# A change to a kernel

A Trainium2 kernel in raw Bass. Each change is traced through the code before it is run; then its result is given, and at the end why.

## The inputs

From the reference program:

~~~python
D_MODEL = 1024
BATCH = 1
SEQ = 512
DEPTH = 2
N_A_LAYERS = DEPTH // 2
N_B_LAYERS = DEPTH - N_A_LAYERS
GLA_HEADS = 4
GLA_DK = D_MODEL // 2 // GLA_HEADS
GLA_DV = D_MODEL // GLA_HEADS
GLA_GATE_RANK = 16
GLA_GATE_NORM = 16.0
GLA_CHUNK = 64
FOX_HEADS = 16
FOX_DH = D_MODEL // FOX_HEADS
FOX_BLOCK = 128
N_EXPERTS = 16
N_GROUPS = 4
EXPERTS_PER_GROUP = N_EXPERTS // N_GROUPS
TOP_K = 2
D_EXPERT = D_MODEL // 2
ALPHA = float((2 * DEPTH) ** 0.25)
BETA = float((8 * DEPTH) ** -0.25)
LN_EPS = 1e-5
RMS_EPS = 1e-6
kernel_name = "yoco_gla_fox_grouped_moe_deepnorm"
_drawn_inputs = setup_inputs
def setup_inputs(seed: int = 0) -> dict:
    key = jax.random.key(seed)
    ks = jax.random.split(key, 24)
    def nrm(k, shape, scale):
        return jax.random.normal(k, shape, jnp.float32) * scale
    HK = GLA_HEADS * GLA_DK
    HV = GLA_HEADS * GLA_DV
    FD = FOX_HEADS * FOX_DH
    s_in = D_MODEL ** -0.5
    x = nrm(ks[0], (BATCH, SEQ, D_MODEL), 1.0)
    gla_w_in = jnp.concatenate([
        nrm(ks[1], (N_A_LAYERS, D_MODEL, 2 * HK), s_in),
        nrm(ks[2], (N_A_LAYERS, D_MODEL, HV), s_in * BETA),
        nrm(ks[3], (N_A_LAYERS, D_MODEL, HV + GLA_GATE_RANK), s_in),
    ], axis=-1)
    gla_w_gk = nrm(ks[4], (N_A_LAYERS, GLA_GATE_RANK, HK), GLA_GATE_RANK ** -0.5)
    gla_b_gk = nrm(ks[5], (N_A_LAYERS, HK), 0.1)
    gla_norm_g = 1.0 + nrm(ks[6], (N_A_LAYERS, GLA_DV), 0.02)
    gla_w_out = nrm(ks[7], (N_A_LAYERS, HV, D_MODEL), (HV ** -0.5) * BETA)
    kv_w = jnp.concatenate([
        nrm(ks[8], (D_MODEL, FD), s_in),
        nrm(ks[9], (D_MODEL, FD), s_in * BETA),
        nrm(ks[10], (D_MODEL, FOX_HEADS), s_in),
    ], axis=-1)
    forget_bias = jax.random.uniform(ks[11], (FOX_HEADS,), jnp.float32, minval=1.0, maxval=4.0)
    fox_w_qg = nrm(ks[12], (N_B_LAYERS, D_MODEL, 2 * FD), s_in)
    fox_w_out = nrm(ks[13], (N_B_LAYERS, FD, D_MODEL), (FD ** -0.5) * BETA)
    router_w = nrm(ks[14], (D_MODEL, N_EXPERTS), s_in)
    router_bias = nrm(ks[15], (N_EXPERTS,), 0.01)
    moe_w_gate = nrm(ks[16], (DEPTH, N_EXPERTS, D_MODEL, D_EXPERT), s_in)
    moe_w_up = nrm(ks[17], (DEPTH, N_EXPERTS, D_MODEL, D_EXPERT), s_in)
    moe_w_down = nrm(ks[18], (DEPTH, N_EXPERTS, D_EXPERT, D_MODEL), (D_EXPERT ** -0.5) * BETA)
    ln_g = 1.0 + nrm(ks[19], (DEPTH, 2, D_MODEL), 0.02)
    ln_b = nrm(ks[20], (DEPTH, 2, D_MODEL), 0.02)
    return {"x": x, "gla_w_in": gla_w_in, "gla_w_gk": gla_w_gk, "gla_b_gk": gla_b_gk,
            "gla_norm_g": gla_norm_g, "gla_w_out": gla_w_out, "kv_w": kv_w,
            "forget_bias": forget_bias, "fox_w_qg": fox_w_qg, "fox_w_out": fox_w_out,
            "router_w": router_w, "router_bias": router_bias, "moe_w_gate": moe_w_gate,
            "moe_w_up": moe_w_up, "moe_w_down": moe_w_down, "ln_g": ln_g, "ln_b": ln_b}
def setup_inputs(seed=0):
    import zlib
    import numpy as np
    out = dict(_drawn_inputs(seed))
    spreads = {}
    factors = {'gla_norm_g': 2.938}
    for name, (base, spread) in spreads.items():
        noise = np.random.default_rng([zlib.crc32(name.encode()), seed]).standard_normal(out[name].shape)
        drawn = base * np.exp(spread * noise) if base else spread * noise
        out[name] = __import__('jax').numpy.asarray(drawn.astype(out[name].dtype))
    for name, factor in factors.items():
        out[name] = (out[name] * factor).astype(out[name].dtype)
    return out
~~~

## The kernel

This version passes the check below. Parts that the changes do not touch are left out, as marked.

~~~python
from contextlib import ExitStack
import concourse.bass as bass
from concourse import mybir
F32 = mybir.dt.float32
F32R = mybir.dt.float32r
BF16 = mybir.dt.bfloat16
I32 = mybir.dt.int32
U32 = mybir.dt.uint32
ALU = mybir.AluOpType
ACT = mybir.ActivationFunctionType
AX = mybir.AxisListType
P = 128
BANK = 512
class Steps:
    def __init__(self, sem):
        self.sem, self.n = sem, 0
    def mark(self, ins):
        self.n += 1
        ins.then_inc(self.sem, 1)
    def settle(self, eng):
        eng.wait_ge(self.sem, self.n)
def yoco_trunk(nc, x, gla_w_in, gla_w_gk, gla_b_gk, gla_norm_g, gla_w_out, kv_w, forget_bias, fox_w_qg,
               fox_w_out, router_w, router_bias, moe_w_gate, moe_w_up, moe_w_down, ln_g, ln_b, out):
    _, S, D = x.shape
    DEPTH, E, _, DE = moe_w_gate.shape
    RANK, HK = gla_w_gk.shape[1:]
    DV = gla_norm_g.shape[1]
    HV = gla_w_out.shape[1]
    H_A = HV // DV
    DK = HK // H_A
    H_B = forget_bias.shape[0]
    DH = fox_w_out.shape[1] // H_B
    CH = 64
    GROUPS = 4
    EPG = E // GROUPS
    T = S // P
    K = D // P
    KE = DE // P
    CPT = P // CH
    ALPHA = float((2 * DEPTH) ** 0.25)
    LN_EPS, RMS_EPS, GATE_NORM = 1e-5, 1e-6, 16.0
    BIG = float(4 * S)
    NEG = -1e37
    LOW = -3e38
    assert DEPTH == 2 and T == 4 and K == 8 and DK == P and S == BANK and DE == BANK and DH == 64
    h_rows = nc.dram_tensor("h_rows", [S, D], F32).ap()
    cum_rows = nc.dram_tensor("cum_rows", [2, 16, S], F32).ap()
    y_rows = nc.dram_tensor("y_rows", [2 * S, D], F32).ap()
    RING, PAIRED = 6, 5
    CHUNKS = 4
    GLA_PIECES = 8
    FOX_PIECES = 10
    MOE_PIECES = 3 * E
    gla0, fox0 = 0, GLA_PIECES
    BODY = 4
# ... lines 56 to 65 left out
    def mix_piece(n):
        L, p = (0, n) if n < fox0 else (1, n - fox0)
        return L, p, 2 * p % PAIRED, (2 * p + 1) % PAIRED
    def released_for(n, high):
        L, p, lo_slot, hi_slot = mix_piece(n)
        turn = p + high - 2
        if p + high >= 2 + (not high):
            return before_mix[L] + turn
        if L == 0:
            return 0
        return before_mix[1] - (3 if (hi_slot if high else lo_slot) < 3 else 0)
    ctx = ExitStack()
    with ctx:
        def sb(name, shape, dt=F32):
            return ctx.enter_context(nc.sbuf_tensor(name, shape, dt))
        def sem(name):
            return ctx.enter_context(nc.semaphore(name))
# ... lines 83 to 85 left out
        H = sb("resid", [P, T, D])
# ... lines 87 to 119 left out
        ps = ctx.enter_context(nc.psum_tensor("ps", [P, 8, BANK], F32))
        def at(off, *dims):
            n = 1
            for d in dims:
                n *= d
            v = arena[:, off:off + n]
            if len(dims) == 2:
                v = v.rearrange("p (a b) -> p a b", a=dims[0])
            if len(dims) == 3:
                v = v.rearrange("p (a b c) -> p a b c", a=dims[0], b=dims[1])
            return v
# ... lines 131 to 159 left out
        info = spare[:, 3 * BANK:3 * BANK + T * (E + 3) * 4].rearrange("p (t e c) -> p t e c", t=T, c=4)
        ysum = at(2048, 2, 2 * D)
        rt = [at(14656 + 64 * n, T, E) for n in range(12)]
        rs = [at(14656 + 64 * 12 + 16 * n, T, GROUPS) for n in range(8)]
# ... lines 164 to 185 left out
        lnp_loaded = sem("lnp_loaded")
        ln_stats, ln_rstd, ln_bias, ln_norm, ln_scaled, ln_ready = (
            sem(n) for n in ("ln_stats", "ln_rstd", "ln_bias", "ln_norm", "ln_scaled", "ln_ready"))
        h_stored = sem("h_stored")
        counted = sem("counted")
# ... lines 191 to 200 left out
        c_copy, c_rank, c_hot, c_tbl, c_idx, c_gat, c_xt, c_xe, c_gu, c_silu, c_hid, c_ht, c_he, c_y, c_ya, c_yd, c_sca = (
            sem("cold_" + n) for n in ("copy", "rank", "hot", "tbl", "idx", "gathered", "xt", "xt_ev", "gate_up", "silu",
                                       "hid", "ht", "ht_ev", "y", "y_act", "y_dve", "scattered"))
        y_loaded = [sem("y_loaded0"), sem("y_loaded1")]
        fl_done, fl_z, fl_abs, fl_ln, f_ready, cum_done, cum_ev, cum_stored = (
            sem(n) for n in ("fl_done", "fl_z", "fl_abs", "fl_ln", "f_ready", "cum_done", "cum_ev", "cum_stored"))
# ... lines 207 to 210 left out
        SCORE_BANKS = (0, 1, 6, 7)
        KV_BANKS = (4, 2)
        units = []
        def plan(kind, piece, block, engine):
            units.append((kind, piece, block, engine))
# ... lines 216 to 222 left out
        U_GLA_TAIL = len(units)
# ... lines 224 to 229 left out
        U_FOX = len(units)
# ... lines 231 to 233 left out
        U_QUARTERS = len(units)
# ... lines 235 to 239 left out
        U_FOX_TAIL = len(units)
# ... lines 241 to 246 left out
        U_END = len(units)
        def taken(u):
            e = units[u][3]
            return (ev_act if e == "act" else ev_dve), sum(1 for x_ in units[:u + 1] if x_[3] == e)
        tails = [(U_GLA_TAIL, mix, gate_a, ACT.Silu), (U_FOX_TAIL, o_b, gate_b, ACT.Sigmoid)]
        TP_X, TP_MIX, TP_RT, TP_L0 = 0, [1, 4], [2, 5], 3
        def split_chunk(n, q):
            _, _, lo_slot, hi_slot = mix_piece(n)
            c = slice(q * (K * BANK // CHUNKS), (q + 1) * (K * BANK // CHUNKS))
            return ring[:, lo_slot, c], ring_r[:, hi_slot, c], ring_r[:, lo_slot, c]
        block = ctx.enter_context(nc.Block())
        @block.sync
        def _(sp):
            for t in range(T):
                sp.dma_start(H[:, t, :], x[0, t * P:(t + 1) * P, :]).then_inc(x_loaded[t], 16)
            def load(slot, src):
                dst = ring[:, slot, :].rearrange("p (k n) -> p k n", k=src.shape[1])
                sp.dma_start(dst, src).then_inc(w_loaded[slot], 16)
            def cols(w, c):
                return w[:, c * BANK:(c + 1) * BANK].rearrange("(k p) n -> p k n", p=P)
            def straight(n0, srcs):
                for m, src in enumerate(srcs):
                    n = n0 + m
                    if n == 1:
                        sp.wait_ge(par_loaded, 16 * 8)
                    if n == fox0 + 2:
                        for done in y_loaded:
                            sp.wait_ge(done, 32)
                    if released_for(n, False):
                        sp.wait_ge(w_free, released_for(n, False))
                    load(mix_piece(n)[2], src)
            def experts(L):
                sp.wait_ge(w_free, before_moe[L])
                with sp.Fori(0, E // BODY) as i:
                    for j in range(BODY):
                        e = i * BODY + j
                        for m, w in enumerate((moe_w_gate, moe_w_up, moe_w_down)):
                            n = 3 * j + m
                            src = w[L][bass.ds(e, 1), :, :].rearrange("e (k p) f -> p (e k) f", p=P)
                            if n == 3:
                                sp.wait_ge(gathered[1], 16 * (9 * L + 1))
                            sp.wait_ge(w_free, i * (3 * BODY) + before_moe[L] + n - RING + 1)
                            load(n % RING, src)
# ... lines 290 to 296 left out
        def _(pool):
# ... lines 298 to 300 left out
            def const(ins):
                n_const[0] += 1
                ins.then_inc(consts, 1)
            def settle():
                pool.wait_ge(consts, n_const[0])
# ... lines 306 to 323 left out
            const(pool.affine_select(out=causal[:, :], in_=causal[:, :], compare_op=ALU.is_ge, fill=NEG,
                                     base=0, pattern=[[-1, P]], channel_multiplier=1))
            const(pool.affine_select(out=chunk_sums[:, 0:P], in_=chunk_sums[:, 0:P], compare_op=ALU.is_ge,
                                     fill=0.0, base=0, pattern=[[1, P]], channel_multiplier=-1))
            const(pool.affine_select(out=chunk_sums[:, P:2 * P], in_=chunk_sums[:, P:2 * P],
                                     compare_op=ALU.is_gt, fill=0.0, base=0, pattern=[[-1, P]],
                                     channel_multiplier=1))
            settle()
            const(pool.affine_select(out=chunk_sums[:, CH:P], in_=chunk_sums[:, CH:P], compare_op=ALU.is_ge,
                                     fill=0.0, base=-CH, pattern=[[0, P - CH]], channel_multiplier=1))
            const(pool.affine_select(out=chunk_sums[:, P:P + CH], in_=chunk_sums[:, P:P + CH],
                                     compare_op=ALU.is_gt, fill=0.0, base=CH, pattern=[[0, CH]],
                                     channel_multiplier=-1))
            def inverse_deviation(N, t):
                pool.wait_ge(ln_stats, N * T + t + 1)
                pool.tensor_tensor(ln_r[:, t, 1:2], ln_r[:, t, 0:1], half[:, 0:1], ALU.pow).then_inc(ln_rstd, 1)
            def layer_norm_rows(N):
                for s in range(T + 1):
                    if s < T:
                        inverse_deviation(N, s)
                    if s >= 1:
                        pool.wait_ge(ln_ready, N * T + s)
                        pool.dma_start(h_rows[(s - 1) * P:s * P, :], H[:, s - 1, :]).then_inc(h_stored, 16)
            def layer_norm_shift(N):
                for s in range(T + 2):
                    if s < T:
                        inverse_deviation(N, s)
                    if s >= 2:
                        t = s - 2
                        pool.wait_ge(ln_scaled, (N // 2) * T + t + 1)
                        pool.wait_ge(lnp_loaded, 32 * (N + 1))
                        pool.tensor_tensor(H[:, t, :], H[:, t, :], ln_p[:, 1, :], ALU.add).then_inc(ln_ready, 1)
            def load_ln(N):
                L, which = divmod(N, 2)
                for m, w in enumerate((ln_g, ln_b)):
                    pool.dma_start(ln_p[:, m, :], w[L, which:which + 1, :].to_broadcast([P, D])
                                   ).then_inc(lnp_loaded, 16)
            def gather(dst, rows, done):
                pool.sem_inc(moves, 1)
                pool.indirect_dma_start(out=dst, out_offset=None, in_=h_rows,
                                        in_offset=bass.IndirectOffsetOnAxis(ap=rows, axis=0),
                                        bounds_check=last_row[0], oob_is_err=False).then_inc(done, 16)
            def scatter(src, rows, done):
                pool.sem_inc(moves, 1)
                pool.indirect_dma_start(out=y_rows, out_offset=bass.IndirectOffsetOnAxis(ap=rows, axis=0),
                                        in_=src, in_offset=None,
                                        bounds_check=last_row[1], oob_is_err=False).then_inc(done, 16)
            def experts(L):
                TB, XT, EX, SC = 19 * L, 17 * L + 1, 16 * L + 1, 8 * L + 1
                if L == 0:
                    for dst, done in ((yb[0:1, 0, 0:P], scattered[0]), (yb[0:1, 1, 0:P], scattered[1]),
                                      (cyb[0:1, 0:P], c_sca)):
                        pool.dma_start(dst, x[0, 0:1, 0:P]).then_inc(done, 16)
                for n in range(2):
                    pool.memset(xg[:, n, :], 0.0).then_inc(pads_clear, 1)
                pool.memset(cxg, 0.0).then_inc(pads_clear, 1)
                pool.wait_ge(pads_clear, 3 * (L + 1))
                pool.wait_ge(h_stored, 64 * (L + 1))
                for e in range(2):
                    pool.wait_ge(tbl_ev, 2 * (TB + e + 1))
                    gather(xg[:, e, :], tokv[:, e, 0:1], gathered[e])
                pool.wait_ge(counted, L + 1)
                with pool.Fori(0, E // BODY) as i:
                    for j in range(BODY):
                        e = i * BODY + j
                        n = pool.value_load(counts[0:1, bass.ds(e, 1)], min_val=0, max_val=S)
                        pool.wait_ge(tbl_ev, (e + TB + 3) * 2)
                        pool.wait_ge(xt_done, (e + XT + 1) * 2)
                        gather(xg[:, j % 2, :], tokv[:, (j + 2) % 4, 0:1], gathered[j % 2])
                        pool.wait_ge(y_act, e + EX + 1)
                        pool.wait_ge(y_dve, e + EX + 1)
                        scatter(yb[:, j % 2, :], tokv[:, j % 4, 1:2], scattered[j % 2])
                        with pool.If(n > P):
                            before = pool.value_load(parts[0:1, bass.ds(e, 1)], min_val=0, max_val=6 * E + 1)
                            with pool.Fori(0, 3) as m:
                                c = before + m
                                pool.wait_ge(c_sca, c * 16)
                                pool.wait_ge(c_idx, (c + 1) * 2)
                                gather(cxg, cold_rows[:, 0:1], c_gat)
                                pool.wait_ge(c_ya, c + 1)
                                pool.wait_ge(c_yd, c + 1)
                                scatter(cyb, cold_rows[:, 1:2], c_sca)
                            pool.wait_ge(c_sca, (before + 3) * 16)
                            pool.nop()
                        with pool.Else():
                            pool.nop()
                        pool.nop()
                for n in range(2):
                    pool.wait_ge(gathered[n], 16 * 9 * (L + 1))
                    pool.wait_ge(scattered[n], 16 * (SC + 8))
                y_by_choice = y_rows.rearrange("(c t p) d -> t p c d", c=2, p=P)
                for t in range(T):
                    if t >= 2:
                        pool.wait_ge(ln_stats, (2 * L + 1) * T + t - 1)
                    pool.dma_start(ysum[:, t % 2, :].rearrange("p (c d) -> p c d", c=2),
                                   y_by_choice[t]).then_inc(y_loaded[t % 2], 16)
            pool.wait_ge(sq_done, T * H_A)
            pool.wait_ge(rms_in, 1)
            pool.tensor_tensor(rms, ssq, half[:, 0:T * H_A], ALU.pow).then_inc(rms_out, 1)
            pool.wait_ge(normed, 1)
            load_ln(0)
            layer_norm_rows(0)
            load_ln(1)
            experts(0)
            layer_norm_shift(1)
            pool.wait_ge(ln_ready, 2 * T)
            for buf in (qa, ka):
                pool.memset(buf[DH:DH + 2, :, :, :], 1.0).then_inc(one_rows, 1)
            pool.wait_ge(one_rows, 2)
            pool.wait_ge(cum_ev, 2)
            pool.dma_start(cum_rows.rearrange("a h s -> h a s"), cumT[0:H_B, :, :]).then_inc(cum_stored, 16)
            pool.wait_ge(cum_stored, 16)
            for c in range(4):
                if c >= 2:
                    pool.wait_ge(pv_done, 16 * (c - 1))
                for buf, row, src in ((qa, DH + 1, 0), (ka, DH, 1)):
                    pool.dma_start(buf[row:row + 1, c % 2, :, :], cum_rows[src:src + 1, 4 * c:4 * c + 4, :]
                                   ).then_inc(cum_put[c % 2], 16)
            pool.wait_ge(pv_ev, 64)
# ... lines 443 to 452 left out
        def _(pe):
            def transpose_tile(turn, t, src):
                for kk in range(2):
                    if 4 * turn + t:
                        pe.wait_ge(tp_dve, 2 * (4 * turn + t) - 1 + kk)
                    for j in range(4):
                        mm = pe.transpose(ps[:, kk, j * P:(j + 1) * P],
                                          src[:, t, (4 * kk + j) * P:(4 * kk + j + 1) * P], ident[:, :])
                    mm.then_inc(tp_done, 1)
            def products(o, left, right, k):
                pe.matmul(o, left[0], right[0], start=k == 0, stop=False)
                pe.matmul(o, left[0], right[1], start=False, stop=False)
                return pe.matmul(o, left[1], right[0], start=False, stop=k == K - 1)
            def hT_block(k, cols):
                return hT_hi[:, k, cols], hT_lo[:, k, cols]
            def unit(u, frees=0):
# ... lines 469 to 476 left out
                for k in range(K):
                    if first and k % (K // CHUNKS) == 0:
                        pe.wait_ge(w_low, CHUNKS * piece + k // (K // CHUNKS) + 1)
                    if kind in ("qa", "ka", "qb", "kb"):
# ... lines 481 to 489 left out
            def marker(frees):
                pe.matmul(ps[:, 7, BANK - 2:BANK], ident[:, :], ident[:, 0:2], start=True, stop=True
                          ).then_inc(w_free, frees)
            def narrow(t, w):
                n = 2 * w.shape[3]
                for k in range(K):
                    for m, part in enumerate(hT_block(k, slice(t * P, (t + 1) * P))):
                        mm = pe.matmul(ps[:, 6, t * n:(t + 1) * n], part,
                                       w[:, k, :, :].rearrange("p a n -> p (a n)"),
                                       start=k == 0 and m == 0, stop=k == K - 1 and m == 1)
                return mm
            def tail(L):
# ... lines 502 to 522 left out
            def router(L):
                pe.wait_ge(rt_picked, L + 1)
                for t in range(T):
                    for s in range(t + 1):
                        pe.matmul(ps[:, 6, t * E:(t + 1) * E], (upto_b if s == t else ones_b)[:, :], picked_b[:, s, :],
                                  start=s == 0, stop=s == t)
                for s in range(T):
                    mm = pe.matmul(ps[:, 6, T * E:(T + 1) * E], ones_b[:, :], picked_b[:, s, :],
                                   start=s == 0, stop=s == T - 1)
                mm.then_inc(rt_ranks, 1)
            def experts(L):
                TB, XT, EX = 19 * L, 17 * L + 1, 16 * L + 1
# ... lines 535 to 538 left out
                def table(e, hots):
                    for s in range(T):
                        mm = pe.matmul(ps[:, 7, 0:4], hots[:, s * P:(s + 1) * P],
                                       info[:, s, bass.ds(e, 1), :].rearrange("p e c -> p (e c)")
                                       if not isinstance(e, int) else info[:, s, e, :],
                                       start=s == 0, stop=s == T - 1)
                    return mm
                def turn_rows(src, done):
                    for kk in range(2):
                        for j in range(4):
                            mm = pe.transpose(ps[:, kk, j * P:(j + 1) * P],
                                              src[:, (4 * kk + j) * P:(4 * kk + j + 1) * P], ident[:, :])
                        mm.then_inc(done, 1)
                def w_of(n, k):
                    return ring[:, n % RING, :].rearrange("p (k n) -> p k n", k=k)
                def gate_up(xT, n, bank):
                    for k in range(K):
                        mm = pe.matmul(ps[:, bank, :], xT[:, k * P:(k + 1) * P], w_of(n, K)[:, k, :],
                                       start=k == 0, stop=k == K - 1)
                    return mm
                def down(n, rest=None):
                    w = w_of(n, KE)
                    for b in range(2):
                        for k in range(KE):
                            if rest is not None and b == 0 and k == 1:
                                pe.wait_ge(ht_ev, rest)
                            mm = pe.matmul(ps[:, 4 + b, :], hidT[:, k * P:(k + 1) * P],
                                           w[:, k, b * BANK:(b + 1) * BANK], start=k == 0, stop=k == KE - 1)
                    return mm
                def turn_hidden():
                    for k in range(KE):
                        mm = pe.transpose(ps[:, 6, k * P:(k + 1) * P], hid[:, k * P:(k + 1) * P], ident[:, :])
                    return mm
# ... lines 572 to 585 left out
                        def piece(n):
                            pe.wait_ge(w_loaded[n % RING], i * (16 * 3 * BODY // RING)
                                       + 16 * (slot_base[L][n % RING] + n // RING + 1))
# ... lines 589 to 645 left out
            for f in range(H_A):
                unit(f, frees=1 if f == H_A - 1 else 0)
            pe.wait_ge(gr_ev, 2)
            for t in range(T):
                if t >= 1:
                    pe.wait_ge(z_abs, t)
                pe.matmul(ps[:, 6, :], gr_in[:, t * P:(t + 1) * P], wgk, start=True, stop=True).then_inc(z_done, 1)
            for u in range(H_A, 2 * H_A):
                unit(u, frees=1 if u == 2 * H_A - 1 else 0)
            for u in range(2 * H_A, U_GLA_TAIL):
                unit(u, frees=1 if u % T == T - 1 else 0)
            def decay_sums(h):
                pe.wait_ge(gk_ready, T) if h == 0 else pe.wait_ge(bc_exp, 6 * h)
                for t in range(T):
                    mm = pe.matmul(ps[:, t // 2, (t % 2) * 2 * P:(t % 2 + 1) * 2 * P],
                                   gk[:, t, h * DK:(h + 1) * DK], chunk_sums[:, :], start=True, stop=True)
                    if t % 2:
                        mm.then_inc(bc_done, 1)
            for s in (ev_act, ev_dve):
                pe.wait_ge(s, sum(1 for x_ in units[:U_GLA_TAIL] if x_[3] == ("act" if s is ev_act else "dve")))
            decay_sums(0)
            for h in range(H_A):
                b = h % 2
                pe.wait_ge(decayed, 3 * (h + 1))
                if h:
                    pe.wait_ge(kt_ev, h)
                for t in range(T):
                    mm = pe.transpose(ps[:, 2, t * P:(t + 1) * P], k_end[:, b, t * P:(t + 1) * P], ident[:, :])
                mm.then_inc(kt_done, 1)
                if h:
                    pe.wait_ge(att_ev, h)
                for t in range(T):
                    mm = pe.matmul(ps[:, 3, t * P:(t + 1) * P], k_inv[:, b, t * P:(t + 1) * P],
                                   q_a[:, h, t * P:(t + 1) * P], start=True, stop=True)
                mm.then_inc(att_done, 1)
                if h + 1 < H_A:
                    decay_sums(h + 1)
                pe.wait_ge(kt_ev, h + 1)
                for t in range(T):
                    if t == 1:
                        pe.wait_ge(att_ev, h + 1)
                    elif 2 * h + t >= 2:
                        pe.wait_ge(st_done, 7 * h + 2 * t - 2 if t else 7 * h - 1)
                    for c in range(CPT if t < T - 1 else 1):
                        mm = pe.matmul(ps[:, KV_BANKS[t % 2] + c, 0:DV],
                                       k_tok[c * CH:(c + 1) * CH, t, :],
                                       mix[c * CH:(c + 1) * CH, t, h * DV:(h + 1) * DV], start=True, stop=True)
                    mm.then_inc(kv_done, 1)
                pe.wait_ge(att_ev, h + 1)
                for t in range(T):
                    if 4 * h + t >= 2:
                        pe.wait_ge(o_ev, 4 * h + t - 1)
                    pe.wait_ge(st_done, 7 * h + 2 * t + 1)
                    bank = ps[:, 6 + t % 2, 0:DV]
                    mm = pe.matmul(bank, att[:, t, :], mix[:, t, h * DV:(h + 1) * DV], start=True, stop=False,
                                   skip_group_check=True)
                    for c in range(CPT):
                        n = CPT * t + c
                        if n:
                            mm = pe.matmul(ps[c * CH:(c + 1) * CH, 6 + t % 2, 0:DV],
# ... lines 706 to 712 left out
            for s in range(T + 1):
                if s < T:
                    pe.wait_ge(ln_ready, T + s + 1)
                    transpose_tile(TP_L0, s, H)
                if s >= 1:
                    pe.wait_ge(tp_dve, 2 * (4 * TP_L0 + s))
                    mm = narrow(s - 1, gkf)
                    if s == T:
# ... lines 721 to 732 left out
            for c in range(4):
                for m in range(4):
                    last = c % 2 == 1 and m in (1, 3)
                    unit(U_QUARTERS + 4 * c + m, frees=1 if last else 0)
                b = c % 2
# ... lines 738 to 740 left out
                def scores(r):
                    g, (s, i) = 16 * c + r, divmod(r, T)
                    if g >= 4:
                        pe.wait_ge(p_done, g - 3)
                    pe.matmul(ps[:, SCORE_BANKS[g % 4], 0:(i + 1) * P], qa[0:DH + 2, b, s, i * P:(i + 1) * P],
                              ka[0:DH + 2, b, s, 0:(i + 1) * P], start=True, stop=True).then_inc(sc_done, 1)
                def turn(r):
                    g, i = 16 * c + r, r % T
                    pe.wait_ge(p_done, g + 1)
                    if g >= 2:
                        pe.wait_ge(pt_ev, g - 1)
                    for n in range(i + 1):
                        mm = pe.transpose(ps[:, 2 + g % 2, n * P:(n + 1) * P], prob[:, g % 2, n * P:(n + 1) * P],
                                          ident[:, :])
                    mm.then_inc(pt_done, 1)
                def values(r):
                    g, (s, i) = 16 * c + r, divmod(r, T)
                    hd = 4 * c + s
                    pe.wait_ge(pt_ev, g + 1)
                    if g >= 2:
                        pe.wait_ge(pv_ev, g - 1)
                    for n in range(i + 1):
                        mm = pe.matmul(ps[:, 4 + g % 2, 0:DH], prob_t[:, g % 2, n * P:(n + 1) * P],
                                       v_b[:, n, hd * DH:(hd + 1) * DH], start=n == 0, stop=n == i)
                    mm.then_inc(pv_done, 1)
# ... lines 766 to 777 left out
        def _(act):
# ... lines 779 to 791 left out
            def split_narrow(m):
                act.wait_ge(par_loaded, 16 * 8)
                if m == 2:
                    act.wait_ge(gr_done, 1)
                act.copy((gkf, rw, gkf)[m][:, :, 0, :], raw[m]).then_inc(par_high, 1)
            def split(n, chunks=range(CHUNKS)):
                L, p, lo_slot, _ = mix_piece(n)
                for q in chunks:
                    if q == 0:
                        act.wait_ge(w_loaded[lo_slot], 16 * landed[n])
                        if released_for(n, True):
                            act.wait_ge(w_free, released_for(n, True))
                    w, high, _ = split_chunk(n, q)
                    act.copy(high, w).then_inc(w_high, 1)
            def take_tile(turn, t):
                for kk in range(2):
                    act.wait_ge(tp_done, 8 * turn + 2 * t + kk + 1)
                    act.copy(hT_hi[:, 4 * kk:4 * kk + 4, t * P:(t + 1) * P],
                             ps[:, kk, :].rearrange("p (k n) -> p k n", k=4)).then_inc(tp_act, 1)
            def take(u):
# ... lines 812 to 822 left out
                elif kind == "qb":
                    c, f = blk
                    if f == 0 and c >= 2:
                        act.wait_ge(pv_done, 16 * (c - 1))
                    own.mark(act.mul(qa[0:DH, c % 2, 2 * f, :], ps[0:DH, 2 + u % 4, :], float(DH) ** -0.5))
                    ins = act.mul(qa[0:DH, c % 2, 2 * f + 1, :], ps[DH:P, 2 + u % 4, :], float(DH) ** -0.5)
                ins.then_inc(ev_act, 1)
            def tail(L):
                u0, _, gate, func = tails[L]
                out_piece = units[u0 + 8][1]
                def gate_unit(m):
                    u = u0 + m
                    act.wait_ge(proj_done, u + 1)
                    if m >= 2:
                        act.wait_ge(gated, 8 * L + m - 1)
                    act.activation(gate[:, m % 2, :], ps[:, 2 + u % 4, :], func).then_inc(ev_act, 1)
# ... lines 839 to 841 left out
                for s in range(T + 1):
                    if s < T:
                        gate_unit(T + s)
                    if s >= 1:
                        take_tile(TP_MIX[L], s - 1)
                split(out_piece + 1)
                for s in range(T + 1):
                    if s >= 1:
                        take_tile(TP_RT[L], s - 1)
                    if s < T:
                        normalise(2 * L, s)
            def normalise(N, t):
                act.wait_ge(ln_bias, N * T + t + 1)
                act.activation(H[:, t, :], H[:, t, :], ACT.Identity, bias=ln_r[:, t, 2:3],
                               scale=ln_r[:, t, 1:2]).then_inc(ln_norm, 1)
            def router(L):
                act.wait_ge(rt_in, L + 1)
                act.activation(rt[1], rt[0], ACT.Exp).then_inc(rt_exp, 1)
            def experts(L):
                XT, EX = 17 * L + 1, 16 * L + 1
                if L == 0:
                    for s, n in ((xt_ev, 2), (silu_done, 1), (y_act, 1), (c_xe, 2), (c_silu, 1), (c_ya, 1)):
                        act.sem_inc(s, n)
                def take_rows(dst, at_done, base):
                    for kk in range(2):
                        act.wait_ge(at_done, base + kk + 1)
                        yield act.copy(dst[:, kk * BANK:(kk + 1) * BANK], ps[:, kk, :])
                act.wait_ge(counted, L + 1)
                for ins in take_rows(xgT[:, 0, :], xt_done, 2 * XT):
                    ins.then_inc(xt_ev, 1)
                with act.Fori(0, E // BODY) as i:
                    for j in range(BODY):
                        e = i * BODY + j
                        n_rows = act.value_load(counts[0:1, bass.ds(e, 1)], min_val=0, max_val=S)
                        act.wait_ge(gate_mm, e + EX + 1)
                        act.wait_ge(hid_done, e + EX)
                        act.activation(silu, ps[:, 2, :], ACT.Silu).then_inc(silu_done, 1)
                        for ins in take_rows(xgT[:, (j + 1) % 2, :], xt_done, (e + XT + 1) * 2):
                            ins.then_inc(xt_ev, 1)
                        act.wait_ge(y_mm, e + EX + 1)
                        act.wait_ge(scattered[j % 2], (i * 2 + 8 * L + 1 + j // 2) * 16)
                        act.copy(yb[:, j % 2, 0:BANK], ps[:, 4, :]).then_inc(y_act, 1)
                        with act.If(n_rows > P):
                            before = act.value_load(parts[0:1, bass.ds(e, 1)], min_val=0, max_val=6 * E + 1)
                            with act.Fori(0, 3) as m:
                                c = before + m
                                for ins in take_rows(cxgT, c_xt, c * 2):
                                    ins.then_inc(c_xe, 1)
                                act.wait_ge(c_gu, c + 1)
                                act.wait_ge(hid_done, e + EX + 1)
                                act.wait_ge(c_hid, c)
                                act.activation(silu, ps[:, 2, :], ACT.Silu).then_inc(c_silu, 1)
                                act.wait_ge(c_y, c + 1)
                                act.wait_ge(c_sca, c * 16)
                                act.copy(cyb[:, 0:BANK], ps[:, 4, :]).then_inc(c_ya, 1)
                        with act.Else():
                            act.nop()
                        act.nop()
            for t in range(T):
                take_tile(TP_X, t)
            split_narrow(0)
            split_narrow(1)
# ... lines 904 to 916 left out
            for t in range(T):
                own.settle(act)
                act.activation(z_t[:, t, :], z_t[:, t, :], ACT.Ln, bias=1.0).then_inc(z_ln, 1)
            split(gla0 + 3)
            for u in range(2 * H_A, 2 * H_A + T):
# ... lines 922 to 925 left out
            def exps(h):
                b = h % 2
                for m in range(2):
                    act.wait_ge(bc_done, 2 * h + m + 1)
                    if h >= 2 and m == 0:
                        act.wait_ge(o_ev, 4 * (h - 1))
                    src = ps[:, m, :].rearrange("p (t c n) -> p t c n", t=2, c=2)
                    cols = slice(m * 2 * P, (m + 1) * 2 * P)
                    for dst, part, sign in ((e_bc, 0, 1.0), (k_inv, 0, -1.0), (k_end, 1, 1.0)):
                        act.activation(dst[:, b, cols].rearrange("p (t n) -> p t n", t=2), src[:, :, part, :],
                                       ACT.Exp, scale=sign).then_inc(bc_exp, 1)
            exps(0)
            for h in range(H_A):
                if h + 1 < H_A:
                    exps(h + 1)
                split(gla0 + 5, range(h, h + 1))
                for t in range(T):
                    act.wait_ge(o_ev, 4 * h + t + 1)
                    if 4 * h + t:
                        act.wait_ge(sq_done, 4 * h + t)
                    act.activation(squares, mix[:, t, h * DV:(h + 1) * DV], ACT.Square,
                                   accum_out=ssq[:, t * H_A + h:t * H_A + h + 1]).then_inc(sq_done, 1)
            tail(0)
            router(0)
            experts(0)
            split(fox0)
            split(fox0 + 1)
            for s in range(T + 2):
                if s < T:
                    normalise(1, s)
                if s >= 2:
                    take_tile(TP_L0, s - 2)
            act.wait_ge(fl_z, 1)
            own.mark(act.activation(f_tmp, f_tmp, ACT.Abs))
            own.settle(act)
            own.mark(act.activation(f_tmp, f_tmp, ACT.Exp, scale=-1.0))
            own.settle(act)
            act.activation(f_tmp, f_tmp, ACT.Ln, bias=1.0).then_inc(fl_ln, 1)
            for p in range(2):
                for t in range(T):
                    take(U_FOX + T * p + t)
                split(fox0 + 2 + p)
            for c in range(4):
                for m in range(4):
                    take(U_QUARTERS + 4 * c + m)
                for r in range(16):
                    if c % 2 and r % 2 == 0:
                        q = r // 2
                        split(fox0 + 4 + c - 1 + q // CHUNKS, range(q % CHUNKS, q % CHUNKS + 1))
                    g, i = 16 * c + r, r % T
                    act.wait_ge(sc_max, g + 1)
                    if g >= 2:
                        act.wait_ge(pt_done, g - 1)
                    if g == 0:
                        act.wait_ge(cum_stored, 16)
                    act.activation(prob[:, g % 2, 0:(i + 1) * P], ps[:, SCORE_BANKS[g % 4], 0:(i + 1) * P], ACT.Exp,
                                   bias=nmax[:, g:g + 1], accum_out=rsum[:, g:g + 1]).then_inc(p_done, 1)
            tail(1)
            router(1)
# ... lines 985 to 988 left out
        def _(dve):
            own = Steps(dve_step)
            def do(ins):
                own.mark(ins)
                own.settle(dve)
            def split_narrow(m):
                w = (gkf, rw, gkf)[m]
                dve.wait_ge(par_high, m + 1)
                dve.tensor_tensor(w[:, :, 1, :], narrow_raw[:, m, :].rearrange("p (k n) -> p k n", k=K),
                                  w[:, :, 0, :].bitcast(F32), ALU.subtract).then_inc(par_low, 1)
            def split(n, chunks=range(CHUNKS)):
                for q in chunks:
                    dve.wait_ge(w_high, CHUNKS * n + q + 1)
                    w, high, low = split_chunk(n, q)
                    dve.tensor_tensor(low, w, high.bitcast(F32), ALU.subtract).then_inc(w_low, 1)
            def take_tile(turn, t):
                for kk in range(2):
                    dve.wait_ge(tp_act, 2 * (4 * turn + t) + kk + 1)
                    block = slice(4 * kk, 4 * kk + 4), slice(t * P, (t + 1) * P)
                    dve.tensor_tensor(hT_lo[:, block[0], block[1]], ps[:, kk, :].rearrange("p (k n) -> p k n", k=4),
                                      hT_hi[:, block[0], block[1]].bitcast(F32), ALU.subtract).then_inc(tp_dve, 1)
            def take(u):
# ... lines 1011 to 1021 left out
                elif kind == "kb":
                    c, f = blk
                    if f == 0 and c >= 2:
                        dve.wait_ge(pv_done, 16 * (c - 1))
                    own.mark(dve.tensor_copy(ka[0:DH, c % 2, 2 * f, :], ps[0:DH, 2 + u % 4, :]))
                    ins = dve.tensor_copy(ka[0:DH, c % 2, 2 * f + 1, :], ps[DH:P, 2 + u % 4, :])
                ins.then_inc(ev_dve, 1)
            def statistics(N, t):
                for p in range(2):
                    own.mark(dve.bn_stats(ln_bn[:, t, p, :], H[:, t, p * BANK:(p + 1) * BANK]))
                own.settle(dve)
                do(dve.bn_aggr(ln_mv[:, t, :], ln_bn[:, t, :, :].rearrange("p a b -> p (a b)")))
                dve.tensor_scalar(ln_r[:, t, 0:1], ln_mv[:, t, 1:2], LN_EPS, None, ALU.add).then_inc(ln_stats, 1)
            def bias(N, t):
                dve.wait_ge(ln_rstd, N * T + t + 1)
                dve.scalar_tensor_tensor(out=ln_r[:, t, 2:3], in0=ln_mv[:, t, 0:1], scalar=-1.0,
                                         in1=ln_r[:, t, 1:2], op0=ALU.mult, op1=ALU.mult).then_inc(ln_bias, 1)
            def gain(N, t):
                dve.wait_ge(ln_norm, N * T + t + 1)
                dve.wait_ge(lnp_loaded, 32 * (N + 1))
                return dve.tensor_tensor(H[:, t, :], H[:, t, :], ln_p[:, 0, :], ALU.mult)
            def tail(L):
                u0, src, gate, _ = tails[L]
                out_piece = units[u0 + 8][1]
                def gate_heads(m):
                    p, t = units[u0 + m][2]
                    dve.wait_ge(*taken(u0 + m))
                    v = src[:, t, p * BANK:(p + 1) * BANK]
                    dve.tensor_tensor(v, v, gate[:, m % 2, :], ALU.mult).then_inc(gated, 1)
# ... lines 1051 to 1053 left out
                for s in range(T + 1):
                    if s < T:
                        gate_heads(T + s)
                    if s >= 1:
                        take_tile(TP_MIX[L], s - 1)
                split(out_piece + 1)
                def add(t):
                    for p in range(2):
                        u = u0 + 8 + 2 * t + p
                        dve.wait_ge(proj_done, u + 1)
                        hp = H[:, t, p * BANK:(p + 1) * BANK]
                        dve.scalar_tensor_tensor(out=hp, in0=hp, scalar=ALPHA, in1=ps[:, 2 + u % 4, :],
                                                 op0=ALU.mult, op1=ALU.add).then_inc(ev_dve, 1)
                    dve.wait_ge(*taken(u0 + 8 + 2 * t + 1))
                for s in range(T + 1):
                    if s < T:
                        add(s)
                        statistics(2 * L, s)
                        bias(2 * L, s)
                        do(gain(2 * L, s))
                        dve.tensor_tensor(H[:, s, :], H[:, s, :], ln_p[:, 1, :], ALU.add).then_inc(ln_ready, 1)
                    if s >= 1:
                        take_tile(TP_RT[L], s - 1)
            def router(L):
                def over_e(v):
                    return v.unsqueeze(2).to_broadcast([P, T, E])
                def each_t(v, n):
                    return v.unsqueeze(1).to_broadcast([P, T, n])
# ... lines 1082 to 1105 left out
                def first_largest(v, iota, n, hit, key, most, low):
                    def wide(a):
                        return a.unsqueeze(2).to_broadcast([P, T, n])
                    do(dve.tensor_reduce(most, v, AX.X, ALU.max))
                    do(dve.tensor_tensor(hit, v, wide(most), ALU.is_equal))
                    do(dve.tensor_scalar(hit, hit, -float(n), None, ALU.mult))
                    do(dve.tensor_tensor(key, hit, each_t(iota, n), ALU.add))
                    do(dve.tensor_reduce(low, key, AX.X, ALU.min))
                    do(dve.tensor_tensor(hit, key, wide(low), ALU.is_equal))
# ... lines 1115 to 1164 left out
            def experts(L):
                TB, EX, SC = 19 * L, 16 * L + 1, 8 * L + 1
# ... lines 1167 to 1170 left out
                def take_table(rows, gate, done):
                    dve.tensor_scalar(rows, ps[:, 7, 0:2], BIG, None, ALU.add).then_inc(done, 1)
                    dve.tensor_reduce(gate, ps[:, 7, 2:4], AX.X, ALU.add).then_inc(done, 1)
                def hidden(gate):
                    return dve.scalar_tensor_tensor(out=hid, in0=silu, scalar=gate, in1=ps[:, 3, :],
                                                    op0=ALU.mult, op1=ALU.mult)
# ... lines 1177 to 1221 left out
                                                  cold_rank[:, s:s + 1], None, ALU.is_equal).then_inc(c_hot, 1)
                                dve.wait_ge(c_tbl, c + 1)
                                dve.wait_ge(c_sca, c * 16)
                                take_table(cold_rows[:, :], cold_gate[:, :], c_idx)
                                dve.wait_ge(c_silu, c + 1)
                                dve.wait_ge(c_idx, (c + 1) * 2)
                                hidden(cold_gate[:, 0:1]).then_inc(c_hid, 1)
                                dve.wait_ge(c_ht, c + 1)
                                dve.tensor_copy(hidT, ps[:, 6, :]).then_inc(c_he, 1)
                                dve.wait_ge(c_y, c + 1)
                                dve.tensor_copy(cyb[:, BANK:2 * BANK], ps[:, 5, :]).then_inc(c_yd, 1)
                        with dve.Else():
                            dve.nop()
                        dve.nop()
                def add(t):
                    dve.wait_ge(y_loaded[t % 2], 16 * (2 * L + t // 2 + 1))
                    do(dve.scalar_tensor_tensor(out=H[:, t, :], in0=H[:, t, :], scalar=ALPHA,
                                                in1=ysum[:, t % 2, 0:D], op0=ALU.mult, op1=ALU.add))
                    do(dve.tensor_tensor(H[:, t, :], H[:, t, :], ysum[:, t % 2, D:2 * D], ALU.add))
                if L == 0:
                    split(fox0)
                    split(fox0 + 1)
                N = 2 * L + 1
                for s in range(T + 3):
                    if s < T:
                        add(s)
                        statistics(N, s)
                    if 1 <= s <= T:
                        bias(N, s - 1)
                    if 2 <= s <= T + 1:
                        gain(N, s - 2).then_inc(ln_scaled, 1)
                    if s >= 3 and L == 0:
                        take_tile(TP_L0, s - 3)
            dve.wait_ge(consts, 17)
            own.mark(dve.tensor_copy(upto_b[:, :], upto[:, :]))
            own.mark(dve.tensor_copy(ones_b[:, :], one[:, :].to_broadcast([P, P])))
            dve.memset(gr_in, 1.0).then_inc(gr_ev, 1)
            for t in range(T):
                take_tile(TP_X, t)
            split_narrow(0)
            split_narrow(1)
            split(gla0)
            split(gla0 + 1)
            dve.wait_ge(gr_done, 1)
            dve.wait_ge(gr_ev, 1)
            dve.tensor_copy(gr_in[0:RANK, :], ps[0:RANK, 6, :]).then_inc(gr_ev, 1)
            for t in range(T):
                dve.wait_ge(z_done, t + 1)
                dve.tensor_scalar(gk[:, t, :], ps[:, 6, :], 0.0, None, ALU.min).then_inc(z_min, 1)
            z_t = states.rearrange("p a b -> p (a b)").rearrange("p (t n) -> p t n", t=T)
            split_narrow(2)
            split(gla0 + 2)
            for u in range(H_A, 2 * H_A):
                take(u)
            split(gla0 + 3)
            for t in range(T):
# ... lines 1278 to 1284 left out
            def decay(h):
                b = h % 2
                dve.wait_ge(bc_exp, 6 * (h + 1))
                dve.scalar_tensor_tensor(out=q_a[:, h, :], in0=q_a[:, h, :], scalar=float(DK) ** -0.5,
                                         in1=e_bc[:, b, :], op0=ALU.mult, op1=ALU.mult).then_inc(decayed, 1)
                for v in (k_inv, k_end):
                    dve.tensor_tensor(v[:, b, :], v[:, b, :], k_a[:, h, :], ALU.mult).then_inc(decayed, 1)
# ... lines 1292 to 1351 left out
            def values_out(g):
                hd, i = divmod(g, T)
                dve.wait_ge(pv_done, g + 1)
                dve.tensor_scalar(o_b[:, i, hd * DH:(hd + 1) * DH], ps[:, 4 + g % 2, 0:DH], rinv[:, g:g + 1],
                                  None, ALU.mult).then_inc(pv_ev, 1)
            for c in range(4):
                for m in range(4):
                    take(U_QUARTERS + 4 * c + m)
                for r in range(16 + 3):
                    if c % 2 and r < 16 and r % 2 == 0:
                        q = r // 2
                        split(fox0 + 4 + c - 1 + q // CHUNKS, range(q % CHUNKS, q % CHUNKS + 1))
# ... lines 1364 to 1386 left out
def one_hots4(dve, e, dst, done, ranks, slot1):
    T = ranks.shape[1]
    for s in range(T):
        ptr = ranks[:, s, e:e + 1] if isinstance(e, int) else ranks[:, s, bass.ds(e, 1)]
        ins = dve.tensor_scalar(dst[:, s * P:(s + 1) * P], slot1[:, :], ptr, None, ALU.is_equal)
    ins.then_inc(done, 1)
_INS = ["x", "gla_w_in", "gla_w_gk", "gla_b_gk", "gla_norm_g", "gla_w_out", "kv_w", "forget_bias", "fox_w_qg",
        "fox_w_out", "router_w", "router_bias", "moe_w_gate", "moe_w_up", "moe_w_down", "ln_g", "ln_b"]
_OUTS = [((1, 512, 1024), "float32")]
def kernel(**inputs):
# ... lines 1397 to 1402 left out
    for name in _INS:
        a = _np.ascontiguousarray(inputs[name])
        arrays[f"in_{name}_dram"] = a
        args.append(nc.dram_tensor(f"in_{name}_dram", a.shape, _mybir.dt.from_np(a.dtype), kind="ExternalInput").ap())
    for i, (shape, dtype) in enumerate(_OUTS):
        dt = _mybir.dt.from_np(_np.dtype(dtype))
        args.append(nc.dram_tensor(f"out_{i}_dram", shape, dt, kind="ExternalOutput").ap())
# ... lines 1410 to 1413 left out
~~~

## The check

Each version is built for the chip and then run in the instruction-level simulator with its race detector on. The run must end, and the outputs must be finite and agree with the reference within bounds. A version can fail by a data race, a semaphore race, a deadlock, NaN or inf, wrong values, a read of memory that it has not written, or a refusal by the build. The simulator fills memory that was never written with NaN and refuses most reads of bytes that still belong to an earlier tile.

## Change 1, to the kernel above

~~~diff
--- before.py
+++ after.py
@@ -344,12 +344,17 @@
                     if s >= 1:
                         pool.wait_ge(ln_ready, N * T + s)
                         pool.dma_start(h_rows[(s - 1) * P:s * P, :], H[:, s - 1, :]).then_inc(h_stored, 16)
+            def load_results(t):
+                pool.dma_start(ysum[:, t % 2, :].rearrange("p (c d) -> p c d", c=2),
+                               y_rows.rearrange("(c t p) d -> t p c d", c=2, p=P)[t]).then_inc(y_loaded[t % 2], 16)
             def layer_norm_shift(N):
-                for s in range(T + 2):
+                for s in range(T + 1):
                     if s < T:
                         inverse_deviation(N, s)
-                    if s >= 2:
-                        t = s - 2
+                    if s + 2 < T:
+                        load_results(s + 2)
+                    if s >= 1:
+                        t = s - 1
                         pool.wait_ge(ln_scaled, (N // 2) * T + t + 1)
                         pool.wait_ge(lnp_loaded, 32 * (N + 1))
                         pool.tensor_tensor(H[:, t, :], H[:, t, :], ln_p[:, 1, :], ALU.add).then_inc(ln_ready, 1)
@@ -411,12 +416,8 @@
                 for n in range(2):
                     pool.wait_ge(gathered[n], 16 * 9 * (L + 1))
                     pool.wait_ge(scattered[n], 16 * (SC + 8))
-                y_by_choice = y_rows.rearrange("(c t p) d -> t p c d", c=2, p=P)
-                for t in range(T):
-                    if t >= 2:
-                        pool.wait_ge(ln_stats, (2 * L + 1) * T + t - 1)
-                    pool.dma_start(ysum[:, t % 2, :].rearrange("p (c d) -> p c d", c=2),
-                                   y_by_choice[t]).then_inc(y_loaded[t % 2], 16)
+                for t in range(2):
+                    load_results(t)
             pool.wait_ge(sq_done, T * H_A)
             pool.wait_ge(rms_in, 1)
             pool.tensor_tensor(rms, ssq, half[:, 0:T * H_A], ALU.pow).then_inc(rms_out, 1)
@@ -666,6 +667,8 @@
             decay_sums(0)
             for h in range(H_A):
                 b = h % 2
+                if h + 1 < H_A:
+                    decay_sums(h + 1)
                 pe.wait_ge(decayed, 3 * (h + 1))
                 if h:
                     pe.wait_ge(kt_ev, h)
@@ -678,8 +681,6 @@
                     mm = pe.matmul(ps[:, 3, t * P:(t + 1) * P], k_inv[:, b, t * P:(t + 1) * P],
                                    q_a[:, h, t * P:(t + 1) * P], start=True, stop=True)
                 mm.then_inc(att_done, 1)
-                if h + 1 < H_A:
-                    decay_sums(h + 1)
                 pe.wait_ge(kt_ev, h + 1)
                 for t in range(T):
                     if t == 1:
@@ -950,11 +951,11 @@
             experts(0)
             split(fox0)
             split(fox0 + 1)
-            for s in range(T + 2):
+            for s in range(T + 1):
                 if s < T:
                     normalise(1, s)
-                if s >= 2:
-                    take_tile(TP_L0, s - 2)
+                if s >= 1:
+                    take_tile(TP_L0, s - 1)
             act.wait_ge(fl_z, 1)
             own.mark(act.activation(f_tmp, f_tmp, ACT.Abs))
             own.settle(act)
@@ -1242,16 +1243,17 @@
                     split(fox0)
                     split(fox0 + 1)
                 N = 2 * L + 1
-                for s in range(T + 3):
+                for s in range(T + 2):
                     if s < T:
                         add(s)
+                    if 1 <= s <= T:
+                        bias(N, s - 1)
+                    if s < T:
                         statistics(N, s)
                     if 1 <= s <= T:
-                        bias(N, s - 1)
-                    if 2 <= s <= T + 1:
-                        gain(N, s - 2).then_inc(ln_scaled, 1)
-                    if s >= 3 and L == 0:
-                        take_tile(TP_L0, s - 3)
+                        gain(N, s - 1).then_inc(ln_scaled, 1)
+                    if s >= 2 and L == 0:
+                        take_tile(TP_L0, s - 2)
             dve.wait_ge(consts, 17)
             own.mark(dve.tensor_copy(upto_b[:, :], upto[:, :]))
             own.mark(dve.tensor_copy(ones_b[:, :], one[:, :].to_broadcast([P, P])))
~~~

### Trace

1. The hunks in order.
- Pool: a new `load_results(t)` touches `ysum[:, t % 2]`, `y_rows` and `y_loaded[t % 2]`. `layer_norm_shift` issues it for tiles 2 and 3, and its shift of tile t moves from trip t+2 to trip t+1 (`ln_scaled`, `ln_ready`, `H`, `ln_p`).
- Pool `experts`: only tiles 0 and 1 are loaded there, and the explicit `ln_stats` wait goes.
- PE: `decay_sums(h + 1)` (banks 0 and 1, `bc_exp`, `bc_done`) moves ahead of the `decayed` wait.
- ACT: `take_tile(TP_L0, ...)` moves one trip earlier (banks 0 and 1, `hT_hi`, `tp_act`).
- DVE, second norm of each layer: `bias(s-1)` moves before `statistics(s)`, `gain(s-1)` replaces `gain(s-2)`, and `take_tile(s-2)` replaces `take_tile(s-3)`.

2. Removed wait on `ln_stats`. Before, tile t >= 2 waited for `(2 * L + 1) * T + t - 1`: L=0 gives 5 for t=2 and 6 for t=3. Now `inverse_deviation(N, s)` runs first in trip s, with `pool.wait_ge(ln_stats, N * T + t + 1)`: N=1, s=0 gives 5 before `load_results(2)`, and s=1 gives 6 before `load_results(3)`. L=1 gives 13 and 14 both ways. `statistics(N, 0)` follows `add(0)`, whose two reads of `ysum[:, 0]` are settled by `do`. Slot 0 is overwritten only after its reader finished, and slot 1 likewise.

3. Do `y_loaded` counts still hold? Each layer gives every semaphore two increments of 16. L=0 slot 0: `add(0)` waits 16, `add(2)` waits 32. L=1: 48 and 64. Each second load on a semaphore is issued after the first was waited for, through `ln_stats`, so two loads never share a count in flight. The Trainium skill's DMA page warns of exactly that sharing; the chain add(0), statistics(0), Pool wait excludes it. SP's wait for 32 before piece `fox0 + 2` is still met by four loads, and of the pieces from `fox0` on those depend only on `fox0` and `fox0 + 1`, which SP loads first.

4. Is `layer_norm_shift(3)` called? The Pool lines after `pool.wait_ge(pv_ev, 64)` are left out. If it were not, loads 2 and 3 would be missing for L=1. The wait `(N // 2) * T + t + 1` on `ln_scaled` is written for N=1 and N=3, and `gain(...).then_inc(ln_scaled, 1)` runs for both layers, so the printed formula serves N=3.

5. First trips of the norm at L=0, N=1, looking for a cycle.
- DVE s=0: add(0), statistics(0), giving `ln_stats` 5.
- Pool s=0: waits 5, `ln_rstd` 5, load 2.
- DVE s=1: add(1); bias(0) waits `ln_rstd` 5; statistics(1), `ln_stats` 6; gain(0) waits `ln_norm` 5.
- ACT s=0: normalise(0) waits `ln_bias` 5, met by bias(0).
- Pool s=1: inverse for tile 1, load 3, then `ln_scaled` 1, met by gain(0); `ln_ready` becomes 5.
Load 3 is issued before Pool blocks on `ln_scaled`, so DVE can reach add(3).

6. Middle trip. DVE s=2: add(2) waits `y_loaded[0]` 32, from Pool s=0; bias(1) waits `ln_rstd` 6; statistics(2); gain(1) waits `ln_norm` 6, given by ACT s=1 once bias(1) ran. Then take_tile(TP_L0, 0) waits `tp_act` 25 and 26. ACT s=1 does normalise(1), then take_tile(0), which waits `tp_done` 25 and 26. PE gives those after `ln_ready` T+1 = 5, from Pool s=1. PE's own waits for tile 12 are `tp_dve` 23 and 24, met by the end of turn 2. No engine waits for a later action of itself.

7. Last trips. DVE s=3: add(3) needs load 3; bias(2) needs Pool's inverse at s=2, which needs statistics(2) and Pool's shift of tile 0, both earlier. take_tile(1) needs ACT s=2 after normalise(2), fed by bias(2), and PE tile 1 after `ln_ready` 6 from Pool s=2, fed by gain(1). PE tile 1 also waits `tp_dve` 25 and 26, from DVE s=2. DVE s=4 does bias(3), gain(3), take(2), and s=5 does take(3). ACT takes 0 to 3 at s=1 to 4, and Pool shifts 0 to 3 at s=1 to 4. Every tile appears once on each engine.

8. Same-engine hazards from the reordering. `bias(s-1)` reads `ln_mv[:, s-1]`, written by a settled `bn_aggr`, and `ln_r[:, s-1, 1:2]` from Pool behind `ln_rstd`. `gain(s-1)` reads `H[:, s-1]` after ACT's `ln_norm`; `statistics(s)` touches another tile. The Vector engine page says its drain does not protect a read after write, yet every such pair here crosses a semaphore. Pool's shift waits `ln_scaled`, incremented by the multiply itself. `lnp_loaded` 64 is still waited for on both sides.

9. Earlier `hT` writes: can they land on `ysum`? Formerly ACT took tile 0 after normalise(2), hence after add(3); now it may run before add(3), while load 3 is in flight. DVE's take(0) also precedes add(3). `ysum` is `at(2048, 2, 2 * D)`, words 2048 to 6143 of the arena. The declarations of `hT_hi` and `hT_lo` are left out, so their placement cannot be settled from them. Fox needs `hT` live together with the q, k, v and output buffers, while mixing uses only five of six ring slots (`PAIRED = 5`). This points towards storage outside the arena, without proving it. It remains the residual risk.

10. `decay_sums(h + 1)` on PE. It waits `bc_exp` 6*(h+1): 6, 12, 18. `exps(h)` gives six increments, all attached to ACT's reads of banks 0 and 1, so bank contents of head h are consumed before the overwrite. Other GLA work uses bank 2 for k transposes, 3 for attention, 4, 5, 2, 3 for kv, and 6, 7 for outputs; banks 0 and 1 are free of it.

11. Can the earlier wait cycle? At PE h=0 it needs exps(0), which waits only `bc_done` 1 and 2 from `decay_sums(0)`. At h=2 it needs 18, from exps(2), run in ACT's h=1 trip after `o_ev` 4; PE finished head 0 outputs and head 1 outputs before arriving. The splits of `gla0 + 5` between need `w_free` from the projection phase, already issued. At h=3 no sums are added, so none run past head 3.

12. Can the earlier `exps(h+1)` overwrite live data? exps(1) fills parity 1, a different half from head 0's operands. exps(2) reuses parity 0 but waits `o_ev` 4, meaning all four outputs of head 0 were evacuated; these depend on its attention, k transposes and states. exps(3) waits `o_ev` 8. The guard sits at m == 0 and ACT is strict FIFO, so it covers m == 1. The DVE state-update lines are left out; they precede those outputs by `st_done` for all states used.

13. Weighing. Counts, slots and bank reuse agree in every trip. The riskiest new access is the Pool DMA into `ysum[:, 0]` for tile 2, closed by `pool.wait_ge(ln_stats, N * T + t + 1)` in `inverse_deviation`. What stays open is the unseen placement of `hT`. The forecast is a pass.

Verdict before the run: it passes the check (chance of passing: 85 in 100).

### Result

The version passed the check.

## Why change 1 passed

A near version deadlocked:

~~~text
DeadlockException: Deadlock detected!
simulate(): machine quiescent with 22 timeline(s) still parked — deadlock:
  core 0 I-160: parked on SemWait { wait: SyncWait { sync_type: semaphore, id: 204, ant_name: Some("y_loaded1"), wait_mode: sem_ge_imm, wait_value: Some(32), wait_reg: None }, receive_overhead_ns: 0 }
  core 0 I-3251: parked on SemWait { wait: SyncWait { sync_type: semaphore, id: 157, ant_name: Some("ln_ready"), wait_mode: sem_ge_imm, wait_value: Some(5), wait_reg: None }, receive_overhead_ns: 12 }
[cut]
~~~

From that version to this one:

~~~diff
--- before.py
+++ after.py
@@ -345,8 +345,13 @@
                         pool.wait_ge(ln_ready, N * T + s)
                         pool.dma_start(h_rows[(s - 1) * P:s * P, :], H[:, s - 1, :]).then_inc(h_stored, 16)
+            def load_results(t):
+                pool.dma_start(ysum[:, t % 2, :].rearrange("p (c d) -> p c d", c=2),
+                               y_rows.rearrange("(c t p) d -> t p c d", c=2, p=P)[t]).then_inc(y_loaded[t % 2], 16)
             def layer_norm_shift(N):
                 for s in range(T + 1):
                     if s < T:
                         inverse_deviation(N, s)
+                    if s + 2 < T:
+                        load_results(s + 2)
                     if s >= 1:
                         t = s - 1
@@ -412,10 +417,6 @@
                     pool.wait_ge(gathered[n], 16 * 9 * (L + 1))
                     pool.wait_ge(scattered[n], 16 * (SC + 8))
-                y_by_choice = y_rows.rearrange("(c t p) d -> t p c d", c=2, p=P)
-                for t in range(T):
-                    if t >= 2:
-                        pool.wait_ge(ln_stats, (2 * L + 1) * T + t - 1)
-                    pool.dma_start(ysum[:, t % 2, :].rearrange("p (c d) -> p c d", c=2),
-                                   y_by_choice[t]).then_inc(y_loaded[t % 2], 16)
+                for t in range(2):
+                    load_results(t)
             pool.wait_ge(sq_done, T * H_A)
             pool.wait_ge(rms_in, 1)
~~~

The easiest place to break was the new DVE order for N=1. In trip s=1, `bias(N, s - 1)` waits for `ln_rstd` 5 before `statistics(N, s)` can raise `ln_stats` to 6. Pool must therefore publish tile 0's inverse deviation before it needs the statistics of tile 1.

The passing version does this. In `layer_norm_shift`, `inverse_deviation(N, s)` at s=0 waits for `ln_stats` 5 and raises `ln_rstd` to 5. Only then does `load_results(2)` follow. At s=1 the wait for 6 guards load 3, which is issued before Pool waits for `ln_scaled` 1. The same waits protect both `ysum` slots from their readers.

The near version had the same DVE order, but kept all four loads in Pool's `experts`. There the t=3 load waited for `(2 * L + 1) * T + t - 1` = 6 before `layer_norm_shift` began. By the code, DVE waited for `ln_rstd` 5 and Pool for `ln_stats` 6, a cycle.

The message shows the effects: `y_loaded1` never reached 32, since load 3 was not issued, and `ln_ready` never reached 5. I-160 is likely SP's `sp.wait_ge(done, 32)`, and I-3251 likely PE's wait for `T + s + 1`. The two entries that would close the cycle are not among the printed ones. The rule comes from the code's counts.

The trace in hindsight. The forecast was right. Step 5 decided it: it puts `ln_rstd` 5 ahead of `bias(0)` and load 3 ahead of Pool's wait for `ln_scaled` 1. Step 2 shows that the slot guards kept their values 5, 6, 13 and 14. The trace did not say that the old load loop would deadlock with the new DVE order.

Step 4 leaned on left-out Pool lines for `layer_norm_shift(3)`, step 9 guessed where `hT` lies, and step 12 left the state updates unseen. The pass settles for the simulated run that the loads for L=1 arrive and that no race over `hT` and `ysum` was found. It settles nothing about the chip.

To carry over. When a wait on one engine is moved ahead of an increment, check whether the engine that must answer it still waits, in an earlier block, for that same increment. Here that meant comparing `ln_rstd` 5 with `ln_stats` 6 across Pool's `experts` and `layer_norm_shift`.
